# A change to a kernel

A Trainium2 kernel in raw Bass. Each change is traced through the code before it is run; then its result is given, and at the end why.

## The inputs

From the reference program:

~~~python
D_MODEL = 1024
BATCH = 1
SEQ = 256
DEPTH = 1
SC_WIDTH = D_MODEL // 4
SC_GROUPS = 4
SC_KERNEL = 3
SB_HEAD_DIM = 64
SB_HEADS = (D_MODEL // 4) // SB_HEAD_DIM
SB_WIDTH = SB_HEADS * SB_HEAD_DIM
SB_BLOCK = 128
SSM_INNER = D_MODEL // 2
SSM_HEAD_DIM = 64
SSM_HEADS = SSM_INNER // SSM_HEAD_DIM
SSM_GROUPS = 2
SSM_STATE = 64
SSM_CONV = 4
SSM_CHUNK = 256
SSM_CONV_DIM = SSM_INNER + 2 * SSM_GROUPS * SSM_STATE
N_BRANCH = 3
FFN_HIDDEN = -(-8 * D_MODEL // (3 * 256)) * 256
NORM_EPS = 1e-6
N_MOD = 6
PROJ_SIZES = (SC_WIDTH, SC_WIDTH, SC_WIDTH,
              SB_WIDTH, SB_WIDTH, SB_WIDTH,
              SSM_INNER, SSM_CONV_DIM, SSM_HEADS,
              D_MODEL, D_MODEL, D_MODEL)
IN_PROJ = sum(PROJ_SIZES)
MIX_WIDTH = D_MODEL
ATTN_WIDTH = MIX_WIDTH // 2
POOL_WIDTH = MIX_WIDTH - ATTN_WIDTH
N_HEADS = 8
HEAD_DIM = ATTN_WIDTH // N_HEADS
DILATED_BRANCHES = ((128, 1), (512, 4), (2048, 16))
MAX_SPAN = 2048
Q_BLOCK = 128
POOL_WINDOWS = (2, 4, 8, 16)
def setup_inputs(seed=0):
    out = dict(first_inputs(seed))
    for name, value in second_inputs(seed + 1).items():
        if name != "x":
            out[name + "_2"] = value
    return out
def setup_inputs(seed=0):
    import zlib
    import numpy as np
    out = dict(_drawn_inputs(seed))
    spreads = {}
    factors = {'ssm_conv_b': 8.0,
     'ssm_d': 6.394,
     'ssm_norm_w': 4.662,
     'b_ada_2': 5.412,
     'norm1_g_2': 5.341,
     'pool_scale_2': 3.599,
     'norm2_g_2': 3.697}
    for name, (base, spread) in spreads.items():
        noise = np.random.default_rng([zlib.crc32(name.encode()), seed]).standard_normal(out[name].shape)
        drawn = base * np.exp(spread * noise) if base else spread * noise
        out[name] = __import__('jax').numpy.asarray(drawn.astype(out[name].dtype))
    for name, factor in factors.items():
        out[name] = (out[name] * factor).astype(out[name].dtype)
    return out
~~~

## The kernel

This version passes the check below. Parts that the changes do not touch are left out, as marked.

~~~python
from collections import deque
from contextlib import ExitStack
import numpy as np
import concourse.bass as bass
from concourse import mybir
ALU = mybir.AluOpType
ACT = mybir.ActivationFunctionType
F32 = mybir.dt.float32
F32R = mybir.dt.float32r
U32 = mybir.dt.uint32
X = mybir.AxisListType.X
P = 128
D = 1024
T = 256
NT = T // P
KC = D // P
UNIT = 2048
RING = 3
FB = 22
PAIRS = FB // 2
# ... lines 21 to 31 left out
ORDER = [("xbc", j) for j in range(3)] + [("sc", j) for j in range(3)] + [("qk", 0), ("qk", 1), ("v", 0)]
ORDER += [("z", 0), ("z", 1)] + [("gl", j) for j in range(12)]
ORDER += [("br", j) for j in range(4)] + [("wo", j) for j in range(4)]
ORDER += [("gu", 0), ("gu", 1)]
for _i in range(1, PAIRS):
    ORDER += [("gu", 2 * _i), ("dn", _i - 1), ("gu", 2 * _i + 1)]
ORDER += [("dn", PAIRS - 1)]
ORDER += [("qk2", j) for j in range(4)] + [("u2", 0), ("u2", 1), ("v2", 0), ("v2", 1)]
ORDER += [("wo2", j) for j in (1, 3, 0, 2)] + [("wq", j) for j in range(8)]
AT = {name: n for n, name in enumerate(ORDER)}
UNITS = len(ORDER)
SPLIT0 = AT["gu", 0]
SPLITS = AT["wo2", 1] - SPLIT0
# ... lines 45 to 47 left out
MOD_FRONT = 28
MOD_READS = [8, 20, 24, 48]
def DONE(kind, j):
    return AT[kind, j] + 1
# ... lines 52 to 65 left out
for _name, _n in (("c", 8), ("c2", 8), ("mod_b", 96), ("g_pre_mix", 8), ("g_pre_ffn", 8), ("g_post_mix", 8),
                  ("g_post_ffn", 8), ("norm1", 8), ("norm2", 8), ("ssm_b", 6), ("ssm_w", 24), ("sc_w", 6),
                  ("ssm_norm", 4), ("pool_scale", 4), ("ssm_d", 4), ("dt_b", 8), ("a_log", 8),
                  ("ident", P), ("tri", P), ("ones", P), ("suffix", P), ("w_dt", 64),
# ... lines 70 to 75 left out
def build(nc, stream, mod_w, small, x, band, final_g, experts, out):
    with ExitStack() as ctx:
# ... lines 78 to 107 left out
        diag = sb("diag", D)
# ... lines 109 to 113 left out
        cols = sb("cols", 64)
        stat = sb("stat", 64)
        dtb = sb("dtb", 192)
        ps = ctx.enter_context(nc.psum_tensor("ps", [P, 8, 512], F32))
        BM, BX = 2, 7
# ... lines 119 to 125 left out
        def c_(name, a=0, b=None):
            lo, hi = SMALL[name]
            return sm[:, lo + a:(hi if b is None else lo + b)]
        slot = [cut(ring, s * UNIT, UNIT) for s in range(RING)]
        gates = cut(gate_area, 0, 24, T)
        scratch_at, held_at = SMALL["suffix"][0], SMALL["count"][1] - UNIT
        query_w = [cut(mod_ring, n * UNIT, UNIT) for n in range(2)] + [cut(gate_area, n * UNIT, UNIT) for n in range(3)]
        query_w += [sm[:, held_at:held_at + UNIT], cut(areaA, 6144, UNIT), cut(areaB, 6144, UNIT)]
        row = ([cut(areaB, r * UNIT, UNIT) for r in range(3)] + slot + [spare[:, :]]
               + [query_w[0], mT_flat[:, :]] + query_w[1:] + [hT_flat[:, :]])
        def mod_place(m):
            if 2 <= m < 5:
                return cut(gate_area, (m - 2) * UNIT, UNIT)
            if 5 <= m < MOD_EARLY:
                return cut(areaB, (m - 5) * UNIT, UNIT)
            return cut(mod_ring, (m % 2) * UNIT, UNIT)
        def early_bank(j):
            return (BM, BX, BM, BM)[j]
# ... lines 144 to 150 stand in the diff
            return mod_in[m % 2], 16 * ((m - MOD_EARLY) // 2 + 1)
        xbc_raw = cut(areaA, 0, 6, T + 3)
        xbc = cut(areaA, 1554, 6, T)
        sc = cut(areaA, 3090, 6, T)
        cx = cut(areaA, 4626, 2, T + 2)
        ya = cut(areaA, 5142, 2, T)
        qk = cut(areaA, 5654, 4, T)
        v1 = cut(areaA, 6678, NT, T)
        zg = cut(areaA, 7190, 4, T)
        sbl = cut(areaB, 0, 4, 384)
        sba = cut(areaB, 1536, 4, 384)
        decay = cut(areaB, 3072, 8, 384)
        a_rep = cut(areaB, 6144, 16, P)
        x_tok = cut(areaB, 8192, NT, 512)
        yb = cut(areaB, 9216, 2, T)
        yc = cut(areaB, 0, 4, T)
# ... lines 167 to 174 left out
        qk2 = cut(areaA, 0, 8, T)
# ... lines 176 to 183 left out
        diag2 = mod_sum[:, 4 * T:4 * T + D]
# ... lines 185 to 192 left out
        final_row = diag[:, :]
# ... lines 194 to 220 left out
        diag_ready, row_mm, row_ready = sem("diag_ready"), sem("row_mm"), sem("row_ready")
# ... lines 222 to 234 left out
        silu_done, hid_ready, hid_step = sem("silu_done"), sem("hid_ready"), sem("hid_step")
# ... lines 236 to 252 left out
        mod_in = [sem("mod_in0"), sem("mod_in1")]
        mod_early_in = [sem(f"mod_early_in{n}") for n in range(MOD_EARLY)]
        mod_summed, mod_used, mod_read = sem("mod_summed"), sem("mod_used"), sem("mod_read")
# ... lines 256 to 258 left out
        class Steps:
            def __init__(self, eng, s):
                self.eng, self.s, self.n = eng, s, 0
            def __call__(self, ins):
                ins.then_inc(self.s, 1)
# ... lines 264 to 268 left out
        def _(sp):
            n_c, n_late = SMALL["c2"][1], SMALL["pool_w"][0]
            sp.dma_start(sm[:, 0:n_c], small[:, 0:n_c]).then_inc(c_in, 16)
            def load_pair(j):
                for m in (2 * j, 2 * j + 1):
                    sp.dma_start(mod_place(m), mod_w[m]).then_inc(mod_arrived(m)[0], 16)
# ... lines 275 to 286 left out
            def load(i, s, split):
                if split:
                    sp.wait_ge(lo_dve, RING * i + (s - RING + 1 - SPLIT0))
                    sp.wait_ge(lo_pool, RING * i + (s - RING + 1 - SPLIT0))
                else:
                    sp.wait_ge(unit_done, RING * i + (s - RING + 1))
                sp.dma_start(slot[s], stream[bass.ds(RING * i + s, 1)].rearrange("o p n -> p (o n)"))\
                    .then_inc(w_in[s], 16)
            edge, edge2 = (SPLIT0 + RING) // RING, (SPLIT0 + SPLITS + RING) // RING
            with sp.Fori(1, edge) as i:
                for s in range(RING):
                    load(i, s, False)
            for s in range(RING):
                load(edge, s, RING * edge + s >= SPLIT0 + RING)
            with sp.Fori(edge + 1, edge2) as i:
                for s in range(RING):
                    load(i, s, True)
            assert RING * edge2 == SPLIT0 + SPLITS + RING
            def load_query(h):
                sp.dma_start(query_w[h], stream[AT["wq", h]]).then_inc(query_in[h], 16)
            sp.dma_start(spare[:, :], stream[AT["wo2", 2]]).then_inc(wo2_in, 16)
            sp.wait_ge(mod_summed, MODS)
# ... lines 309 to 325 left out
        def _(pe):
            mm = nc.tensor.matmul
            def arrived(kind, j):
                u = AT[kind, j]
# ... lines 330 to 337 left out
            def mod_sum_over_partitions(m, columns=None):
                for b in range(2):
                    if m < MOD_EARLY and not columns:
                        at = 8 * (m % 2) + 2 * (m // 2) + b
                        o = ps[:, early_bank(m // 2), at:at + 1]
                    else:
                        o = columns[b] if columns else ps[:, BM, 2 * m + b:2 * m + b + 1]
                    at = T * sum_place(m) + b * P
                    last = mm(o, mod_sum[:, at:at + P], c_("ones", 0, 1),
                              start=True, stop=True)
                last.then_inc(mod_used, 1)
            def mod_units(*ms):
                for m in ms:
                    pe.wait_ge(mod_summed, m + 1)
                    if m in MOD_READS:
                        pe.wait_ge(mod_read, MOD_EARLY // 2 + MOD_READS.index(m))
                    elif m in (4, 6):
                        pe.wait_ge(mod_read, (1, 3)[m // 2 - 2])
                    mod_sum_over_partitions(m)
            def gemm_T(w, bank, rhs, new=None):
                for b in range(2):
                    for k in range(KC):
# ... lines 360 to 362 left out
                        last = mm(ps[:, bank, b * T:(b + 1) * T], w[:, at:at + P], rhs[:, k, :],
                                  start=(k == 0), stop=(k == KC - 1))
                return last
            def parts(kind, j):
                u = AT[kind, j]
                pe.wait_ge(lo_dve, u - SPLIT0 + 1)
                pe.wait_ge(lo_pool, u - SPLIT0 + 1)
# ... lines 370 to 375 left out
            def gemm3_T(w, bank):
                for b in range(2):
                    for k in range(KC):
                        at = (b * KC + k) * P
                        last = mm3(ps[:, bank, b * T:(b + 1) * T], [v[:, at:at + P] for v in w],
# ... lines 381 to 388 left out
                return n % 2
            def proj_T(kind, j):
                w = arrived(kind, j)
                gemm_T(w, bank_free(), hT).then_inc(unit_done, 1)
            def transposes(n):
                for t in range(NT):
                    pe.wait_ge(xn_ready, NT * n + t + 1)
                    for k in range(KC):
                        last = nc.tensor.transpose(ps[:, B3 + k // 2, (k % 2) * T + t * P:(k % 2) * T + (t + 1) * P],
                                                   xn[:, t, k * P:(k + 1) * P], c_("ident"))
                        if t == NT - 1 and k % 2:
                            last.then_inc(x_T, 1)
            def hT_chunk(n, k):
                if n == 0:
                    pe.wait_ge(hT_act, k + 1)
                elif k >= 4:
# ... lines 405 to 415 stand in the diff
                    broadcast_half(n, h)
            def wide(kind, j, lhs):
                w = arrived(kind, j)
                bank = B3 + 2 * (j // 2)
                for t in range(NT):
                    for k in range(4):
                        kk = 4 * (j % 2) + k
                        last = mm(ps[:, bank + t, :], lhs[:, kk, t * P:(t + 1) * P], w[:, 512 * k:512 * k + 512],
                                  start=(kk == 0), stop=(kk == KC - 1))
                last.then_inc(unit_done, 1)
            pe.wait_ge(small_in, 16)
            mod_units(0, 1)
            transposes(0)
            def xbc_part(j, *ks):
                w = arrived("xbc", j)
                for b in range(2):
                    for k in ks:
                        pe.wait_ge(hT_act, k + 1)
                        at = (b * KC + k) * P
                        last = mm(ps[:, (0, 1, BX)[j], b * T:(b + 1) * T], w[:, at:at + P], hT[:, k, :],
# ... lines 436 to 439 left out
            mod_units(2, 3)
            xbc_part(0, 2, 3)
            mod_units(4, 5)
# ... lines 443 to 445 left out
            mod_units(6, 7)
# ... lines 447 to 454 left out
            for t in range(NT):
                for k in range(KC):
                    last = mm(ps[:, BX, 8 * t:8 * t + 8], hT[:, k, t * P:(t + 1) * P],
# ... lines 458 to 464 left out
            bank = bank_free()
            for t in range(NT):
                for k in range(KC):
                    last = mm(ps[:, bank, t * T:(t + 1) * T], hT[:, k, t * P:(t + 1) * P], w[:, k * T:(k + 1) * T],
# ... lines 469 to 483 left out
            for j in range(12):
                proj_T("gl", j)
                if j in (0, 3, 10):
                    mod_units(*range(8 + 4 * (0, 3, 10).index(j), 12 + 4 * (0, 3, 10).index(j)))
                if j == 2:
                    pe.wait_ge(sb_lk, 1)
                    for h in range(4):
                        sb_scores(h, 0, False)
                        mm(ps[:, B3 + h, P:T], c_("ones"), sbl[:, h, T:T + P], start=False, stop=False)
# ... lines 493 to 496 left out
                if j in (3, 4):
# ... lines 498 to 501 left out
                    for b in range(4):
                        last = nc.tensor.transpose(ps[:, BX, b * P:(b + 1) * P], xbc[:, b, t * P:(t + 1) * P],
                                                   c_("ident"))
                    last.then_inc(xs_T, 1)
                if j == 5:
                    pe.wait_ge(a_ready, 1)
                    pe.wait_ge(x_tok_ready, NT)
                    acs = ps[:, BX, 0:16]
                    mm(acs[:, 0:8], c_("tri"), dtb[:, 16:24], start=True, stop=True)
                    mm(acs[:, 8:16], c_("ones"), dtb[:, 16:24], start=True, stop=False)
                    mm(acs[:, 8:16], c_("tri"), dtb[:, 24:32], start=False, stop=True).then_inc(acs_col_mm, 1)
                if j == 6:
# ... lines 514 to 516 left out
                    for h in range(4):
                        r = slice(64 * (h % 2), 64 * (h % 2) + 64)
                        o = ps[r, BX, (h // 2) * T:(h // 2) * T + T]
# ... lines 520 to 548 left out
                if j == 9:
                    pe.wait_ge(ysq_ready, 1)
                    pe.wait_ge(sb_y, 1)
                    for g in range(2):
                        for b in range(2):
                            last = mm(ps[:, BX, g * T:(g + 1) * T], c_("ones"), ysq[:, 2 * g + b, :], start=(b == 0),
# ... lines 555 to 577 left out
            broadcast_half(0, 0)
            wide("wo", 1, mT)
            broadcast_half(0, 1)
# ... lines 581 to 599 left out
            mod_units(*range(20, 24))
            tile_transposes(1, 1)
            def gate_up(j, bank):
                gemm3_T(parts("gu", j), bank).then_inc(unit_done, 1)
# ... lines 604 to 614 left out
                        last.then_inc(y_tile, 1)
                last.then_inc(unit_done, 1)
            def first_two(kind, new):
                both = (parts(kind, 0), parts(kind, 1))
                for k in (0, 4, 1, 5, 2, 6, 3, 7):
                    hT_chunk(new, k)
                    for j, w in enumerate(both):
                        for b in range(2):
                            at = (b * KC + k) * P
                            last = mm3(ps[:, j, b * T:(b + 1) * T], [v[:, at:at + P] for v in w],
                                       [v[:, k, :] for v in hT_parts], k == 0 and b == 0, k == KC - 1,
                                       skip_group_check=True)
                        if k == KC - 1:
                            last.then_inc(unit_done, 1)
            first_two("gu", 1)
            pe.wait_ge(hid_ready, 1)
            gate_up(2, 0)
# ... lines 632 to 637 stand in the diff
                    u0 = AT["gu", 4] + n
                    pe.wait_ge(lo_dve, 3 * i + (u0 - SPLIT0 + 1 - 6))
                    pe.wait_ge(lo_pool, 3 * i + (u0 - SPLIT0 + 1 - 6))
                    return w_hi[u0 % RING], w_lo[u0 % RING]
                w = parts_of(0)
# ... lines 643 to 662 stand in the diff
                pe.wait_ge(evac, 23 + j - 1)
                gemm3_T(w, j % 2).then_inc(unit_done, 1)
            def token_part(kind, j, t, bank):
                w = parts(kind, j)
                for k in range(4):
                    kk = 4 * j + k
                    last = mm3(ps[:, bank, :], [v[:, kk, t * P:(t + 1) * P] for v in hT_parts],
                               [v[:, 512 * k:512 * k + 512] for v in w], kk == 0, kk == KC - 1)
                return last
            def att_scores(b):
                pe.wait_ge(evac, 27)
                if b:
                    pe.wait_ge(at_read, b)
                for n in range(4):
                    h = 4 * b + n
                    r = slice(64 * (h % 2), 64 * (h % 2) + 64)
                    q, k = qk2[r, h // 2, :], qk2[r, 4 + h // 2, :]
# ... lines 680 to 695 left out
            def att_values(b):
# ... lines 697 to 701 left out
                for n in range(4):
                    h = 4 * b + n
                    r = slice(64 * (h % 2), 64 * (h % 2) + 64)
                    o = ps[r, BX, (n // 2) * T:(n // 2) * T + T]
# ... lines 706 to 715 left out
            broadcast_half(2, 0)
            att_scores(1)
            broadcast_half(2, 1)
            pe.wait_ge(mod_read, MOD_EARLY // 2 + 3)
            token_part("v2", 0, 0, BM)
# ... lines 721 to 728 left out
            pe.wait_ge(row_ready, 6)
            token_part("v2", 0, 1, BX).then_inc(unit_done, 1)
# ... lines 731 to 736 left out
            token_part("v2", 1, 0, BM)
            token_part("v2", 1, 1, BX).then_inc(unit_done, 1)
# ... lines 739 to 778 left out
            def first_scores(t):
                for p in range(2):
                    last = mm(ps[:, BM, (2 * t + p) * P:(2 * t + p + 1) * P],
# ... lines 782 to 789 left out
            broadcast_half(3, 0)
            wo2_part(2, 1).then_inc(unit_done, 1)
            broadcast_half(3, 1)
            broadcast_half(4, 0)
            broadcast_half(4, 1)
# ... lines 795 to 799 left out
            def sub_scores(h):
                pe.wait_ge(evac, 31 + h + 1)
                if h in (1, 3):
                    pe.wait_ge(row_ready, 10 if h == 1 else 12)
                if h >= 2:
                    pe.wait_ge(s_ready, h - 1)
                for t in range(NT):
                    for p in range(2):
                        last = mm(ps[:, (BM, BX)[h % 2], (2 * t + p) * P:(2 * t + p + 1) * P],
# ... lines 809 to 829 left out
            for h in range(1, HEADS):
# ... lines 831 to 834 left out
                if h == 3:
                    pe.wait_ge(s_ready, 2)
                    broadcast_half(5, 0)
                    expert_sums(n, n + 3)
                    broadcast_half(5, 1)
# ... lines 840 to 846 left out
        def _(act):
# ... lines 848 to 874 left out
            def hT_part(n):
                for k in range(KC if n == 0 else 4):
                    act.wait_ge(x_T, KC // 2 * n + (k // 2 + 1 if n == 0 else 2 * (k // 4) + 2))
                    src = transposed(n, k)
                    act.wait_ge(col_ready, 2 * (k // 2) + 2 if n == 0 else (8, 10, 11, 15)[n])
                    scale, bias = (cols[:, c + k:c + k + 1] for c in (16 * n, 16 * n + 8))
                    A(by_tile(hT[:, k, :]), src, ACT.Identity, scale=scale, bias=bias).then_inc(hT_act, 1)
                    if n in (1, 2):
                        A(by_tile(hT_h[:, k, :]), src, ACT.Identity, scale=scale, bias=bias).then_inc(hTh_act, 1)
            def hT_tile(t):
                act.wait_ge(col_ready, 15)
                for k in range(KC):
                    act.wait_ge(x_T, KC // 2 * (3 + t) + 2 * (k // 4) + 2)
                    A(hT[:, k, t * P:(t + 1) * P], ps[:, B3 + t + 2 * (k // 4), (k % 4) * P:(k % 4 + 1) * P],
                      ACT.Identity, scale=cols[:, 48 + k:49 + k], bias=cols[:, 56 + k:57 + k]).then_inc(hT_act, 1)
            def copy_out(kind, j, dst, func=ACT.Identity, scale=1.0, bank=0, w=512):
                act.wait_ge(unit_done, DONE(kind, j))
                src = ps[:, bank, :].rearrange("p (b t) -> p b t", b=2)
                A(dst, src, func, scale=scale).then_inc(evac, 1)
            def split_hi(u, i=0):
                act.wait_ge(w_in[u % RING], i * 16 + 16 * (u // RING + 1))
# ... lines 896 to 904 stand in the diff
            gate_halves = [gate_row[:, 0:512], gate_row[:, 512:1024]]
            act.wait_ge(c_in, 16)
            A(cols[:, 48:64], c_("c", 0, 16), ACT.Silu).then_inc(c_silu, 1)
            act.wait_ge(x_in, 16)
            squares(0, [x_sb[:, t, :] for t in range(NT)], [xn[:, t, :] for t in range(NT)])
            square_root(0, 2)
            act.wait_ge(small_in, 16)
            A(dtb[:, 32:40], c_("a_log"), ACT.Exp).then_inc(a_exp, 1)
            hT_part(0)
            n = 0
            for j in range(3):
                copy_out("xbc", j, xbc_raw[:, 2 * j:2 * j + 2, 3:], bank=(0, 1, BX)[j])
                n += 1
            for j in range(3):
                copy_out("sc", j, sc[:, 2 * j:2 * j + 2, :], bank=n % 2)
                n += 1
# ... lines 921 to 924 left out
            for j in range(2):
                copy_out("qk", j, qk[:, 2 * j:2 * j + 2, :], scale=(0.125 if j == 0 else 1.0), bank=n % 2)
                n += 1
            copy_out("v", 0, v1, bank=n % 2)
# ... lines 929 to 939 left out
            for j in range(2):
                copy_out("z", j, zg[:, 2 * j:2 * j + 2, :], func=ACT.Silu, bank=n % 2)
                n += 1
            for j in range(12):
                copy_out("gl", j, gates[:, 2 * j:2 * j + 2, :], func=ACT.Sigmoid, bank=n % 2)
                n += 1
                if j in (3, 4):
                    act.wait_ge(xs_T, j - 2)
                    A(x_tok[:, j - 3, :], ps[:, BX, :], ACT.Identity).then_inc(x_tok_ready, 1)
# ... lines 949 to 951 left out
                if j == 6:
                    act.wait_ge(sb_out, 1)
                    A(yb, ps[:, BX, :].rearrange("p (b t) -> p b t", b=2), ACT.Identity).then_inc(sb_y, 1)
# ... lines 955 to 962 left out
            row_copy(0, gate_halves)
            act.wait_ge(merged, 4)
            split_hi(SPLIT0)
            A(stat[:, 46:47], c_("ones", 0, 1), ACT.Sqrt)
# ... lines 967 to 978 left out
            x_square_root(1, 1)
            split_hi(SPLIT0 + 1)
            hT_part(1)
            split_hi(SPLIT0 + 2)
            for f in range(2):
                act.wait_ge(unit_done, DONE("gu", f))
                A(sg[:, f, :], ps[:, f, 0:T], ACT.Silu).then_inc(silu_done, 1)
                split_hi(SPLIT0 + 3 + f)
            with act.Fori(1, PAIRS) as i:
                for f in range(2):
                    act.wait_ge(unit_done, 3 * i + (AT["gu", 2 + f] - 3 + 1))
                    act.wait_ge(hid_ready, 2 * i + (f - 1))
                    A(sg[:, f, :], ps[:, f, 0:T], ACT.Silu).then_inc(silu_done, 1)
                    if f == 0:
                        split_hi(SPLIT0 + 5 - 3, i)
                        split_hi(SPLIT0 + 6 - 3, i)
# ... lines 995 to 1001 stand in the diff
                y_square(2, 0, b)
            y_square_root(2, 0)
            act.wait_ge(unit_done, DONE("dn", PAIRS - 1))
            for b in range(2):
                y_square(2, 1, b)
            y_square_root(2, 1)
            x_squares(2, 0)
            x_squares(2, 1)
            x_square_root(2, 0)
            x_square_root(2, 1)
            split_hi(AT["qk2", 2])
            hT_part(2)
            for j in range(4):
                copy_out("qk2", j, qk2[:, 2 * j:2 * j + 2, :], bank=j % 2)
                split_hi(AT["qk2", 3] + j)
            split_hi(AT["v2", 1])
            def token_major(kind, dst, banks):
                act.wait_ge(unit_done, DONE(kind, 1))
                for t in range(NT):
                    A(dst[:, t, :], ps[:, banks[t], :], ACT.Identity).then_inc(evac, 1)
# ... lines 1022 to 1027 left out
            def pT_copy(b):
# ... lines 1029 to 1032 left out
                A(pT, flat_ps[:, at:at + 1536].rearrange("p (a b) -> p a b", a=4), ACT.Identity).then_inc(at_pT, 1)
            def o_copy(b):
                act.wait_ge(at_pv, b + 1)
                A(mT[:, 2 * b:2 * b + 2, :], ps[:, BX, :].rearrange("p (b t) -> p b t", b=2), ACT.Identity)\
# ... lines 1037 to 1041 left out
            row_copy(2, gate_halves)
            att_exp(1)
            act.wait_ge(pool_mm, 1)
            A(pooled, flat_ps[:, 0:1024].rearrange("p (a b) -> p a b", a=4), ACT.Identity).then_inc(pool_ev, 1)
            pT_copy(0)
            act.wait_ge(pool_out, 1)
            for g in range(4):
                A(pool_T[:, g, :], flat_ps[:, g * T:(g + 1) * T], ACT.Identity,
                  scale=c_("pool_scale", g, g + 1)).then_inc(act_step if g < 3 else pool_y, 1)
            step.n += 3
            token_major("v2", v2, (BM, BX))
# ... lines 1053 to 1055 left out
            A(stat[:, 46:47], c_("ones", 0, 1), ACT.Sqrt)
# ... lines 1057 to 1064 left out
            A(cut(qh[:, 0, :], 0, 2, T)[:, :, 0:P], cut(ps[:, 0, :], 0, 2, T)[:, :, 0:P], ACT.Identity)\
                .then_inc(q_first, 1)
            act.wait_ge(s_first_mm, 1)
            A(score[0][:, 0:T], ps[:, BM, 0:T], ACT.Identity).then_inc(s_first, 1)
            row_copy(3, scale_row)
            row_copy(4, shift_row)
            def score_copy(h):
# ... lines 1072 to 1074 left out
                A(score[h], ps[:, (BM, BX)[h % 2], :], ACT.Identity).then_inc(s_ready, 1)
            def head_copy(h):
# ... lines 1077 to 1079 left out
                A(qh[:, h % 2, :], ps[:, h % 2, :], ACT.Identity).then_inc(evac, 1)
# ... lines 1081 to 1084 left out
            def weigh(n):
# ... lines 1086 to 1092 left out
                step(A(weight, weight, ACT.Identity, scale=gate_h[h % 2][:, t, n % TOPK:n % TOPK + 1]))
# ... lines 1094 to 1096 left out
                A(spread_w[n // FEW % 2][:, n % FEW, :], c_("ident"), ACT.Identity, scale=weight)\
# ... lines 1098 to 1103 left out
            A(cut(qh[:, 0, :], 0, 2, T)[:, :, P:T], cut(ps[:, 0, :], 0, 2, T)[:, :, P:T], ACT.Identity).then_inc(evac, 1)
            act.wait_ge(s_mm, 1)
            A(score[0][:, T:2 * T], ps[:, BM, T:2 * T], ACT.Identity).then_inc(s_ready, 1)
            for n in range(EXPERTS_EACH):
                if n:
                    weigh(n)
                for h in range(1, HEADS):
                    first = ROWS_BEFORE_QUERY[h]
                    if n == first + 2:
                        head_copy(h)
                        if h == 3:
                            half_copy(5, 0, gate_halves[0])
                    if h == 3 and n == first + 5:
                        half_copy(5, 1, gate_halves[1])
# ... lines 1118 to 1128 left out
            A(stat[:, 46:47], c_("ones", 0, 1), ACT.Sqrt)
# ... lines 1130 to 1136 left out
            A(xn[:, 1, 512:], y_tmp[:, 0:512], ACT.Identity, scale=stat[:, 45:46]).then_inc(last_out, 1)
# ... lines 1138 to 1140 left out
        def _(pool):
            def load_mods(m0, m1):
                with pool.Fori(m0 // 2, m1 // 2) as i:
                    for n in range(2):
                        pool.wait_ge(mod_summed, 2 * i + (n - 1))
                        pool.sem_inc(pool_go, 1)
                        pool.dma_start(cut(mod_ring, n * UNIT, UNIT),
                                       mod_w[bass.ds(2 * i + n, 1)].rearrange("o p n -> p (o n)"))\
                            .then_inc(mod_in[n], 16)
            load_mods(MOD_EARLY, MOD_FRONT + 2)
            def load_mod(m, i=0):
                pool.wait_ge(mod_summed, i * 2 + (m - 1))
                pool.sem_inc(pool_go, 1)
                pool.dma_start(cut(mod_ring, (m % 2) * UNIT, UNIT),
                               mod_w[bass.ds(i * 2 + m, 1)].rearrange("o p n -> p (o n)")).then_inc(mod_in[m % 2], 16)
            def split_lo(u, i=0):
                s = u % RING
                pool.wait_ge(hi_ready, i * RING + (u - SPLIT0 + 1))
                nc.gpsimd.tensor_tensor(w_lo[s][:, HALF:], slot[s][:, HALF:], w_hi[s][:, HALF:].bitcast(F32),
                                        ALU.subtract).then_inc(lo_pool, 1)
            def hT_split(n):
                for m, k in enumerate(range(4)):
                    pool.wait_ge(hTh_act, 4 * (n - 1) + m + 1)
                    nc.gpsimd.tensor_tensor(hT_l[:, k, :], hT[:, k, :], hT_h[:, k, :].bitcast(F32),
                                            ALU.subtract).then_inc(hT_lo, 1)
            split_lo(SPLIT0)
            split_lo(SPLIT0 + 1)
            hT_split(1)
# ... lines 1169 to 1182 stand in the diff
                split_lo(u)
            pool.wait_ge(rows_open, 1)
            for n in range(EXPERTS_EACH):
                if n % TOPK == 0:
                    pool.wait_ge(idx_ready, n // TOPK + 1 if n == 0 else n // TOPK + 2)
                if n == 8:
                    pool.wait_ge(idx_ready, 2)
                if n == NT * TOPK:
                    pool.wait_ge(row_mm, 12)
                    pool.dma_start(final_row[:, :], final_g).then_inc(final_in, 16)
                if n == 3:
                    pool.wait_ge(unit_done, DONE("wo2", 3))
                if n == 5:
                    pool.wait_ge(unit_done, DONE("wo2", 0))
                if n == 6:
                    pool.wait_ge(unit_done, DONE("wo2", 2))
# ... lines 1199 to 1204 left out
                pool.indirect_dma_start(row[ROW_OF[n]], None, experts,
                                        bass.IndirectOffsetOnAxis(ap=idx[:, n:n + 1], axis=0))\
                    .then_inc(row_in[ROW_OF[n]], 16)
        @block.vector
        def _(dve):
# ... lines 1210 to 1231 left out
            def gate_y(n, t, b):
                half = slice(512 * b, 512 * b + 512)
                dve.wait_ge(y_sq, 4 * (n - 1) + (2 * t + b if n == 2 else 2 * b + t) + 1)
                V.tensor_tensor(xn[:, t, half], ps[:, B3 + 2 * b + t, :], gate_row[:, half], ALU.mult).then_inc(gated, 1)
            def add_y(n, t):
# ... lines 1237 to 1241 left out
                for b in range(2):
                    half = slice(512 * b, 512 * b + 512)
                    V.scalar_tensor_tensor(out=x_sb[:, t, half], in0=xn[:, t, half], scalar=r, in1=x_sb[:, t, half],
# ... lines 1245 to 1269 left out
            def hT_part(n):
                dve.wait_ge(col_ready, (8, 10, 11, 15)[n])
                for k in range(4, KC):
                    dve.wait_ge(x_T, KC // 2 * n + (k // 2 + 1 if n == 0 else 2 * (k // 4) + 2))
                    src = transposed(n, k)
                    scale, bias = (cols[:, c + k:c + k + 1] for c in (16 * n, 16 * n + 8))
                    ins = V.tensor_scalar(by_tile(hT[:, k, :]), src, scale, bias, ALU.mult, ALU.add)
                    if n in (1, 2):
                        step(ins)
                        step(V.tensor_scalar(by_tile(hT_h[:, k, :]), src, scale, bias, ALU.mult, ALU.add))
                        step.wait()
                        ins = V.tensor_tensor(hT_l[:, k, :], hT[:, k, :], hT_h[:, k, :].bitcast(F32), ALU.subtract)
                    ins.then_inc(hT_dve, 1)
            def mod_products(places, first, vec, wait_for):
                o = [mod_sum[:, n * T:(n + 1) * T] for n in (first, first + 1)]
                for k in range(KC):
                    for n in range(2):
                        w = places[n].rearrange("p (k c) -> p k c", k=KC)[:, k, :]
                        if k == 0:
                            ins = V.tensor_scalar(o[n], w, vec[:, k:k + 1], None, ALU.mult)
                        else:
                            wait_for(1 if k < KC - 1 or n == 0 else 0)
                            ins = V.scalar_tensor_tensor(out=o[n], in0=w, scalar=vec[:, k:k + 1], in1=o[n],
                                                         op0=ALU.mult, op1=ALU.add)
                        if k < KC - 1:
                            yield ins
                        else:
                            ins.then_inc(mod_summed, 1)
            def split_lo(u, i=0):
                s = u % RING
                dve.wait_ge(hi_ready, i * RING + (u - SPLIT0 + 1))
                V.tensor_tensor(w_lo[s][:, 0:HALF], slot[s][:, 0:HALF], w_hi[s][:, 0:HALF].bitcast(F32),
                                ALU.subtract).then_inc(lo_dve, 1)
            def mod_units(m0, m1, between=None):
                for m in range(m0, m1, 2):
                    if m == 0:
                        dve.wait_ge(c_silu, 1)
                    elif m >= 4:
                        dve.wait_ge(mod_used, m - 2 if m < MOD_EARLY else max(MOD_EARLY, m - 6))
                    for n in range(2):
                        dve.wait_ge(*mod_arrived(m + n))
                    vec = cols[:, 48 + 8 * (m // 24):56 + 8 * (m // 24)]
                    for at, ins in enumerate(mod_products([mod_place(m), mod_place(m + 1)], sum_place(m), vec,
                                                          step.wait)):
                        step(ins)
                        if at == 3 and between:
                            between()
            def early_columns(j):
                dve.wait_ge(small_in, 16)
                dve.wait_ge(mod_used, 2 * j + 2)
# ... lines 1320 to 1323 left out
                V.scalar_tensor_tensor(out=cols[:, 2 * j:2 * j + 2], in0=modT[:, 8 + 2 * j:10 + 2 * j], scalar=1.0,
                                       in1=c_("g_pre_mix", 2 * j, 2 * j + 2), op0=ALU.add, op1=ALU.mult)\
                    .then_inc(col_ready, 1)
                V.tensor_copy(cols[:, 8 + 2 * j:10 + 2 * j], modT[:, 2 * j:2 * j + 2]).then_inc(col_ready, 1)
            def modulation(m0, m1):
                dve.wait_ge(mod_used, m1)
                V.tensor_tensor(modT[:, 2 * m0:2 * m1], ps[:, BM, 2 * m0:2 * m1], c_("mod_b", 2 * m0, 2 * m1),
# ... lines 1331 to 1333 left out
            diag3 = diag[:, :].rearrange("p (k n) -> p k n", k=8)
            def spread(n, vec):
# ... lines 1336 to 1339 left out
                V.tensor_tensor(diag2.rearrange("p (k n) -> p k n", k=8) if n == 4 else diag3, ident8,
# ... lines 1341 to 1343 left out
            mod_units(0, 2)
            normalise_input()
            mod_units(2, 4, lambda: early_columns(0))
            mod_units(4, 6, lambda: early_columns(1))
            early_columns(2)
            mod_units(6, 8)
            early_columns(3)
            for k in range(4):
                for b in range(6):
# ... lines 1353 to 1357 left out
                    else:
                        step.wait(5)
                        ins = V.scalar_tensor_tensor(out=xbc[:, b, :], in0=xbc_raw[:, b, k:k + T], scalar=w,
                                                     in1=xbc[:, b, :], op0=ALU.mult, op1=ALU.add)
                        if k < 3:
                            step(ins)
                        else:
                            ins.then_inc(conv_done, 1)
# ... lines 1366 to 1370 left out
            step(V.tensor_tensor(lin.rearrange("p (t h) -> p t h", t=NT),
                                 ps[:, BX, 0:16].rearrange("p (t h) -> p t h", t=NT),
# ... lines 1373 to 1377 left out
            mod_units(8, 10)
# ... lines 1379 to 1414 left out
            mod_units(10, 12)
# ... lines 1416 to 1424 left out
            mod_units(12, 18)
# ... lines 1426 to 1428 left out
            mod_units(18, 20)
            dve.wait_ge(acs_col_mm, 1)
            V.tensor_copy(dtb[:, 176:192], ps[:, BX, 0:16]).then_inc(acs_read, 1)
            mod_units(20, 22)
# ... lines 1433 to 1449 left out
            mod_units(22, 24)
# ... lines 1451 to 1460 left out
            V.tensor_scalar(ysq[:, 0:2, :], ps[:, BX, :].rearrange("p (b t) -> p b t", b=2), 1.0 / (2 * P), EPS, ALU.mult,
# ... lines 1462 to 1465 left out
            for b in range(4):
                ins = V.scalar_tensor_tensor(out=yc[:, b, :], in0=yc[:, b, :], scalar=c_("ssm_norm", b, b + 1),
                                             in1=ysq[:, b // 2, :], op0=ALU.mult, op1=ALU.mult)
                if b < 3:
                    step(ins)
            step.wait()
            ins.then_inc(yc_ready, 1)
# ... lines 1473 to 1476 left out
            step(V.scalar_tensor_tensor(out=cols[:, 16:24], in0=modT[:, 32:40], scalar=1.0, in1=c_("g_pre_ffn"),
                                        op0=ALU.add, op1=ALU.mult))
            V.tensor_copy(cols[:, 24:32], modT[:, 24:32]).then_inc(col_ready, 2)
            mod_units(24, 26)
# ... lines 1481 to 1491 left out
                step.wait()
                V.tensor_tensor(mT[:, 2 * j:2 * j + 2, :], pr[0], pr[2], ALU.add).then_inc(merged, 1)
            mod_units(26, MOD_FRONT)
            split_lo(SPLIT0)
            dve.wait_ge(row_ready, 2)
            gate_y(1, 0, 0)
            gate_y(1, 1, 0)
            residual_and_norm(1)
            split_lo(SPLIT0 + 1)
            hT_part(1)
            def hidden(f, i=0):
                dve.wait_ge(silu_done, i * 2 + (f + 1))
                up = ps[:, f, T:2 * T]
                V.tensor_tensor(hid[:, f, :], sg[:, f, :], up, ALU.mult).then_inc(hid_step, 1)
                V.tensor_tensor(hid_h[:, f, :], sg[:, f, :], up, ALU.mult).then_inc(hid_step, 1)
                dve.wait_ge(hid_step, i * 4 + (2 * f + 2))
# ... lines 1508 to 1513 stand in the diff
            step(V.tensor_tensor(modT[:, 40:48], modT[:, 40:48], c_("g_post_ffn"), ALU.mult))
            step.wait()
# ... lines 1516 to 1536 stand in the diff
            step.wait()
            V.tensor_copy(cols[:, 40:48], modT[:, 48:56]).then_inc(col_ready, 1)
            dve.wait_ge(row_ready, 4)
            gate_y(2, 0, 0)
            residual_and_norm(2)
            hT_part(2)
            spread(2, modT[:, 64:72])
            for u in range(AT["qk2", 2], AT["v2", 1]):
                split_lo(u)
            V.scalar_tensor_tensor(out=modT[:, 80:88], in0=modT[:, 80:88], scalar=1.0, in1=c_("norm2"),
                                   op0=ALU.add, op1=ALU.mult).then_inc(col_ready, 2)
            dve.wait_ge(col_ready, 13)
            V.tensor_copy(cols[:, 48:56], modT[:, 80:88]).then_inc(col_ready, 1)
            V.tensor_copy(cols[:, 56:64], modT[:, 72:80]).then_inc(col_ready, 1)
            def att_logits(b):
                dve.wait_ge(at_s, b + 1)
                if b:
                    dve.wait_ge(at_exp, 8)
                for n in range(4):
                    slope = 2.0 ** (-(4 * b + n + 1))
                    ins = V.scalar_tensor_tensor(out=pexp[:, n, :], in0=c_("dist"), scalar=-8.0 * slope,
                                                 in1=ps[:, B3 + n, 0:384], op0=ALU.mult, op1=ALU.add)
                    if n < 3:
                        step(ins)
                ins.then_inc(at_read, 1)
# ... lines 1562 to 1567 left out
            def att_weights(b):
# ... lines 1569 to 1577 left out
                for t, (lo, hi) in enumerate(((0, P), (P, 384))):
                    ins = V.tensor_tensor(p[:, :, lo:hi], p[:, :, lo:hi],
                                          stat[:, 16 + 4 * t:20 + 4 * t].unsqueeze(2).to_broadcast([P, 4, hi - lo]),
                                          ALU.mult)
                    if t == 0:
                        step(ins)
                step.wait()
                ins.then_inc(at_p, 1)
            att_logits(0)
            split_lo(AT["v2", 1])
# ... lines 1588 to 1594 left out
            def last_attention_residual(t):
                if t == 0:
                    dve.wait_ge(row_ready, 6)
# ... lines 1598 to 1617 left out
            def own(ins):
                ins.then_inc(route_step, 1)
# ... lines 1620 to 1743 left out
            def with_rows(t, n, rows, op):
                dve.wait_ge(row_ready, 2 * n + 2)
                dve.wait_ge(x_T, KC // 2 * (4 + t))
                for b in range(2):
                    half = xn[:, t, 512 * b:512 * b + 512]
                    step(V.tensor_tensor(half, half, rows[b], op))
# ... lines 1750 to 1754 left out
            def last_residual(t, b):
                half = slice(512 * b, 512 * b + 512)
                step(V.tensor_tensor(y_tmp[:, half], ps[:, B3 + 2 * t + b, :], gate_row[:, half], ALU.mult))
                step.wait()
                ins = V.tensor_tensor(x_sb[:, t, half], x_sb[:, t, half], y_tmp[:, half], ALU.add)
                if t == 1 or b == 1:
                    ins.then_inc(res_done, 1)
                else:
                    step(ins)
# ... lines 1764 to 1782 left out
            for n in range(8, EXPERTS_EACH):
# ... lines 1784 to 1789 left out
                if n == EXPERTS_EACH - 12:
                    dve.wait_ge(row_ready, 12)
# ... lines 1792 to 1843 left out
def _constants():
# ... lines 1845 to 1858 left out
    return {
        "ident": p == c, "tri": p <= c, "ones": np.ones((P, P)), "suffix": p >= c,
# ... lines 1861 to 1864 left out
def kernel(**inputs):
# ... lines 1866 to 1877 left out
    hidden = FB * P
    gu = f["w_ffn_in"].reshape(KC, P, 2, FB, P).transpose(3, 1, 2, 0, 4).reshape(FB, P, UNIT)
    w2 = f["w_in_2"]
    kinds = {
# ... lines 1882 to 1886 left out
        "wo": _m_units(f["w_o"]), "gu": gu,
        "dn": f["w_ffn_out"].reshape(PAIRS, 2, P, D).transpose(0, 2, 1, 3).reshape(PAIRS, P, UNIT),
        "qk2": _t_units(w2[:, 0:1024]), "v2": _m_units(w2[:, 1024:1536]), "u2": _m_units(w2[:, 1536:2048]),
        "wo2": _m_units(f["w_out_2"]), "wq": _t_units(f["peer_wq_2"]),
    }
    assert hidden == f["w_ffn_out"].shape[0]
# ... lines 1893 to 1927 left out
~~~

## The check

Each version is built for the chip and then run in the instruction-level simulator with its race detector on. The run must end, and the outputs must be finite and agree with the reference within bounds. A version can fail by a data race, a semaphore race, a deadlock, NaN or inf, wrong values, a read of memory that it has not written, or a refusal by the build. The simulator fills memory that was never written with NaN and refuses most reads of bytes that still belong to an earlier tile.

## Change 1, to the kernel above

~~~diff
--- before.py
+++ after.py
@@ -144,7 +144,7 @@
         def sum_place(m):
             if m < MOD_EARLY:
                 return m % 4
-            return m % 8 if m < MOD_FRONT else m % 2
+            return m % 8 if m < MOD_FRONT + 2 else m % 2
         def mod_arrived(m):
             if m < MOD_EARLY:
                 return mod_early_in[m], 16
@@ -405,11 +405,11 @@
                     pe.wait_ge(hT_dve, 4 * (n - 1) + k - 3)
                 else:
                     pe.wait_ge(hT_lo, 4 * (n - 1) + k + 1)
-            def broadcast_half(n, h):
+            def broadcast_half(n, h, bank=BX):
                 pe.wait_ge(diag_ready, n + 1)
-                if 2 * n + h > 0:
+                if bank == BX and 2 * n + h > 0:
                     pe.wait_ge(row_ready, 2 * n + h)
-                mm(ps[:, BX, :], c_("ones"), (diag2 if n == 4 else diag)[:, 512 * h:512 * h + 512], start=True, stop=True)\
+                mm(ps[:, bank, :], c_("ones"), (diag2 if n == 4 else diag)[:, 512 * h:512 * h + 512], start=True, stop=True)\
                     .then_inc(row_mm, 1)
             def broadcast_row(n):
                 for h in range(2):
@@ -632,6 +632,7 @@
             mod_units(*range(24, MOD_FRONT))
             pe.wait_ge(hid_ready, 2)
             down(parts("dn", 0), True, False)
+            mod_units(MOD_FRONT, MOD_FRONT + 1)
             gate_up(3, 1)
             with pe.Fori(2, PAIRS) as i:
                 def parts_of(n):
@@ -643,20 +644,20 @@
                 pe.wait_ge(hid_ready, 2 * i - 1)
                 gemm3_T(w, 0).then_inc(unit_done, 1)
                 for n in range(2):
-                    pe.wait_ge(mod_summed, 2 * i + (25 + n))
-                    mod_sum_over_partitions(n, [ps[:, BM, bass.ds(4 * i + (48 + 2 * n + b), 1)] for b in range(2)])
+                    pe.wait_ge(mod_summed, 2 * i + (27 + n))
+                    mod_sum_over_partitions(n, [ps[:, BM, bass.ds(4 * i + (52 + 2 * n + b), 1)] for b in range(2)])
                 w = parts_of(1)
                 pe.wait_ge(hid_ready, 2 * i)
                 down(w, False, False)
                 gemm3_T(parts_of(2), 1).then_inc(unit_done, 1)
             broadcast_half(1, 0)
-            mod_units(46, 47)
-            broadcast_half(1, 1)
+            broadcast_half(1, 1, 0)
             pe.wait_ge(hid_ready, FB)
             down(parts("dn", PAIRS - 1), False, True)
             tile_transposes(2, 0)
             tile_transposes(2, 1)
             evacs[0] = 24
+            pe.wait_ge(row_ready, 4)
             first_two("qk2", 2)
             for j in range(2, 4):
                 w = parts("qk2", j)
@@ -896,9 +897,9 @@
                 if u >= SPLIT0 + RING:
                     act.wait_ge(unit_done, i * RING + (u - RING + 1))
                 A(w_hi[u % RING], slot[u % RING], ACT.Identity).then_inc(hi_ready, 1)
-            def half_copy(n, h, half):
+            def half_copy(n, h, half, bank=BX):
                 act.wait_ge(row_mm, 2 * n + h + 1)
-                A(half, ps[:, BX, :], ACT.Identity).then_inc(row_ready, 1)
+                A(half, ps[:, bank, :], ACT.Identity).then_inc(row_ready, 1)
             def row_copy(n, halves):
                 for h in range(2):
                     half_copy(n, h, halves[h])
@@ -995,7 +996,8 @@
                     else:
                         split_hi(SPLIT0 + 7 - 3, i)
             act.wait_ge(gated, 4)
-            row_copy(1, gate_halves)
+            half_copy(1, 0, gate_halves[0])
+            half_copy(1, 1, gate_halves[1], 0)
             A(stat[:, 46:47], c_("ones", 0, 1), ACT.Sqrt)
             act.wait_ge(y_tile, 2)
             for b in range(2):
@@ -1169,14 +1171,16 @@
             split_lo(SPLIT0 + 2)
             split_lo(SPLIT0 + 3)
             split_lo(SPLIT0 + 4)
-            with pool.Fori(1, PAIRS - 1) as i:
+            load_mod(MOD_FRONT + 2)
+            load_mod(MOD_FRONT + 3)
+            with pool.Fori(1, PAIRS - 2) as i:
                 split_lo(SPLIT0 + 5 - 3, i)
-                load_mod(28, i)
-                load_mod(29, i)
+                load_mod(30, i)
+                load_mod(31, i)
                 split_lo(SPLIT0 + 6 - 3, i)
                 split_lo(SPLIT0 + 7 - 3, i)
             pool.dma_start(cut(areaA, 4096, 2048), band).then_inc(band_in, 16)
-            for u in range(AT["dn", PAIRS - 1], AT["qk2", 2]):
+            for u in range(AT["gu", 2 * PAIRS - 2], AT["qk2", 2]):
                 split_lo(u)
             hT_split(2)
             for u in range(AT["qk2", 2], SPLIT0 + SPLITS):
@@ -1508,6 +1512,7 @@
                 V.tensor_tensor(hid_l[:, f, :], hid[:, f, :], hid_h[:, f, :].bitcast(F32), ALU.subtract)\
                     .then_inc(hid_ready, 1)
             split_lo(SPLIT0 + 2)
+            mod_units(MOD_FRONT, MOD_FRONT + 2)
             hidden(0)
             hidden(1)
             modulation(20, 24)
@@ -1516,21 +1521,26 @@
             spread(1, modT[:, 40:48])
             split_lo(SPLIT0 + 3)
             split_lo(SPLIT0 + 4)
-            with dve.Fori(1, PAIRS) as i:
+            def ffn_splits_and_hidden(i, products):
                 split_lo(SPLIT0 + 5 - 3, i)
                 dve.wait_ge(unit_done, 3 * i + (AT["dn", 0] - 3 + 1))
                 hidden(0, i)
-                dve.wait_ge(mod_used, 2 * i + 26)
+                products(i)
+                hidden(1, i)
+                split_lo(SPLIT0 + 6 - 3, i)
+                split_lo(SPLIT0 + 7 - 3, i)
+            def second_mods(i):
+                dve.wait_ge(mod_used, 2 * i + 28)
                 for n in range(2):
-                    dve.wait_ge(mod_in[n], 16 * i + (mod_arrived(26)[1]))
+                    dve.wait_ge(mod_in[n], 16 * i + (mod_arrived(28)[1]))
                 own = [0]
-                for ins in mod_products([mod_place(26), mod_place(27)], sum_place(MOD_FRONT), cols[:, 56:64],
+                for ins in mod_products([mod_place(28), mod_place(29)], sum_place(MOD_FRONT + 2), cols[:, 56:64],
                                         lambda n: dve.wait_ge(mod_step, 14 * i + (own[0] - n - 14))):
                     ins.then_inc(mod_step, 1)
                     own[0] += 1
-                hidden(1, i)
-                split_lo(SPLIT0 + 6 - 3, i)
-                split_lo(SPLIT0 + 7 - 3, i)
+            with dve.Fori(1, PAIRS - 1) as i:
+                ffn_splits_and_hidden(i, second_mods)
+            ffn_splits_and_hidden(PAIRS - 1, lambda i: None)
             modulation(24, 48)
             step(V.scalar_tensor_tensor(out=cols[:, 32:40], in0=modT[:, 56:64], scalar=1.0, in1=c_("norm1"),
                                         op0=ALU.add, op1=ALU.mult))
~~~

### Trace

**1. The diff in order.**
- `sum_place`: mods 28 and 29 move from `mod_sum` places 0 and 1 to places 4 and 5.
- `broadcast_half`: takes a `bank`; the `row_ready` wait applies only for `BX`.
- PE before the loop: `mod_units(28, 29)` after dn 0.
- PE loop: mods shift by 2 (wait `2*i + (27 + n)`, column `4*i + 52 + 2n + b`).
- PE after the loop: `mod_units(46, 47)` goes; the half (1,1) goes to bank 0; a `row_ready` 4 wait is added before `first_two("qk2", 2)`.
- ACT: `half_copy` takes a bank; half (1,1) is read from bank 0.
- Pool: mods 30 and 31 load before the loop; the loop ends one trip earlier; the tail splits start at gu 20.
- DVE: `mod_units(28, 30)` before `hidden(0)`; products run in trips 1 to 9, and trip 10 has none.

**2. Mod numbering.** `MOD_FRONT` = 28 and `PAIRS` = 11. DVE makes 28 and 29 in front, then trip i makes 28+2i and 29+2i: i=1 gives 30, 31; i=5 gives 38, 39; i=9 gives 46, 47. PE trip i consumes 26+2i+n: i=2 takes 30, 31; i=10 takes 46, 47. The waits 31 and 32 at i=2, and 47 and 48 at i=10, are m+1. Columns 4i+52 are 2m, ending at 95. All 48 are covered, and `modulation(24, 48)` finds `mod_used` 48.

**3. `mod_sum` reuse.** Do places 4 and 5 still hold an unread sum when 28 is written? Their last users are 20 and 21. `mod_units` at m=28 waits `mod_used` at max(8, 22) = 22, so both were consumed. `diag2` overlays place 4 onward, but only for `n == 4`, later. In the loop, places 0 and 1 were last used by 24 and 25; trip 1 waits `mod_used` 30. Each later trip waits 2i+28, the previous pair consumed. The DVE loop and the PE's `mod_sum_over_partitions(n, ...)` agree on places 0 and 1.

**4. Loads.** `load_mods(8, 30)` brings 8 to 29. `load_mod(30)` waits `mod_summed` 29, which frees ring half 0; `load_mod(31)` waits 30. In the Pool loop, i=1 loads 32, 33 and i=8 loads 46, 47. The DVE threshold at i=1 is 16 + `mod_arrived(28)[1]` = 16+176 = 192, the twelfth load on each half: mod 30. At i=9 it is 320, mod 46. These match.

**5. Pool splits.** Offsets from `SPLIT0`: gu 2i sits at 3i-1, dn i-1 at 3i, gu 2i+1 at 3i+1. The loop splits 3i+2 to 3i+4; i=8 ends at 28. The tail starts at `AT["gu", 20]`, offset 29. No unit is skipped or repeated.

**6. Could the stricter `mod_used` 30 at trip 1 deadlock?** DVE trip 1 waits for dn 0, then hidden(0,1), then for PE's mods 28 and 29. PE does those right after dn 0, needing only `mod_summed` 30, already raised before `hidden(0)`. PE mod 24 needs `mod_read` 6, given by `modulation(20, 24)` after the first two hidden calls; those need gu 0 and gu 1 only. Pool trip 1 needs `mod_summed` 31, raised by DVE before hidden(1,1), and dn 1 needs Pool's later split. There is no cycle. A middle trip, i=5: PE gu 8 needs `hid_ready` 9, given by DVE trip 4, and mod 36 comes from that same trip. It proceeds.

**7. Bank 0 for half (1,1).** Who used bank 0 last? PE trip 10 writes gu 20 there with `gemm3_T(w, 0)`. Its readers are ACT's `A(sg[:, f, :], ps[:, f, 0:T], ACT.Silu)` at i=10, f=0, and DVE's `hidden(0, 10)`, which reads `up = ps[:, f, T:2 * T]` twice. DVE reaches them only after `unit_done` 30 + (AT["dn", 0] - 2), that is dn 9 complete. Its subtraction then raises `hid_ready` to 21.

**8. Is PE ordered after those reads?** PE trip 10 waits `hid_ready` 19, then `mod_summed` 47 and 48, then `hid_ready` 20, does dn 9, then gu 21 into bank 1. `parts_of(2)` waits `lo_dve` at 30+2 = 32. DVE has 5 splits before the loop and three per trip, so 32 is reached at the end of trip 9. Pool's 32nd split needs `hi_ready` 32, from ACT's trip 9, f=1. None of these lies behind hidden(0,10).

Next comes `broadcast_half(1, 0)`: `diag_ready` 2 was given before the loop, and `row_ready` 2 came from row 0. Then `broadcast_half(1, 1, 0)` has only the same `diag_ready` wait, since `bank == BX` is false. `pe.wait_ge(hid_ready, FB)` stands after it.

**9. Does a removed wait matter?** Formerly `mod_units(46, 47)` stood between the halves and waited `mod_summed` 48, raised in DVE trip 10 after hidden(0,10). Now 48 comes from trip 9, before those reads, and that block is gone. So the matmul with `start=True` over all 512 columns of bank 0 is unordered with both hidden(0,10) reads and the ACT Silu read. The PSUM page states that TensorE writing a bank and quadrant while another engine reads it is a collision, and semaphores must guard it. The length of gu 21 may let the reads finish first in time, but it gives no dependency.

**10. The remaining places.** ACT's half (1,1) waits `row_mm` 4, and the new `row_ready` 4 wait protects bank 0 from qk2. Half (1,0) in `BX` is protected by `row_ready` 2, and the next `BX` broadcast by `row_ready` 4. The band load into `areaA` is issued a trip earlier; the layout lines that would show other users are left out, so it is not judged.

**11. Weighing.** The mod renumbering, loads, splits and deadlock question all close. One fault remains, at the end of the feed-forward loop: PE's half (1,1) write to bank 0 has no wait reaching the readers of gu 20. A detector going by semaphore order should report it on any schedule; wrong values would need a late DVE. The forecast is a data race in PSUM bank 0.

Verdict before the run: it fails with a data race (chance of passing: 6 in 100).

### Result

The version failed with a data race.

~~~text
PsumBankConflict: PSUM bank conflict (core 0): PE WRITE(ps) and the earlier Activation READ(ps) both use PSUM bank 0, partitions 0-31, and nothing orders them: the earlier instruction is Activation instruction #130 and engine PE is only synchronized with Activation instructions through #129.
Prior Instruction I-3167 : ACT Activation wait:S[hid_ready]>=R[Activation_tmp_3164] out=[dt.float32@areaA_set:[[8216, 128], [1, 256]]] in=[dt.float32@ps_set:[[4096, 128], [1, 256]], 0, 1, 0] func=ActivationFunctionType.Silu  update:S[silu_done]++1
Current Instruction I-1437 :  PE Matmult wait:S[diag_ready]>=2 out=[dt.float32@ps_set:[[4096, 128], [1, 512]]] in=[dt.float32@diag_set+512:[[1024, 128], [1, 512]], dt.float32@small_set+480:[[3504, 128], [1, 128]]] start_tensor_calc=True stop_tensor_calc=True tile_size=(128, 128) tile_position=(0, 0)  update:S[row_mm]++1
~~~

## Trying a fix

Steps 7 to 9 found this fault. The message's Activation #130, waiting on hid_ready and raising silu_done, is the bank 0 Silu read; I-1437, waiting diag_ready 2, is broadcast_half(1, 1, 0). The repair needs hid_ready FB - 1, which also covers both DVE reads.

~~~diff
--- before.py
+++ after.py
@@ -652,4 +652,5 @@
                 gemm3_T(parts_of(2), 1).then_inc(unit_done, 1)
             broadcast_half(1, 0)
+            pe.wait_ge(hid_ready, FB - 1)
             broadcast_half(1, 1, 0)
             pe.wait_ge(hid_ready, FB)
~~~

hid_ready 21 follows both products of hidden(0, 10), which wait on silu_done 21, so every reader of gu 20 precedes the write. hidden(0, 10) needs dn 9 and gu 20, both issued earlier on PE, so no cycle forms. The existing row_ready 4 wait guards qk2. The remaining risk is a second fault that the early stop hid, such as the earlier band load into areaA; its neighbours are left out, yet it already overlapped the loop's last trip. Chance of passing: 88 in 100.

The patched version passed the check.

The run confirms that the one added wait orders the bank 0 write and that no second fault stood behind the first; it was not run on a chip. The patch cures the fault. It gives up only the freedom for half (1,1) to start before `hidden(0, 10)` ends; the bank change stays. No other printed place needs mending. The remark on the `areaA` neighbours rests on left-out lines.

## Why change 1 failed

The deciding rule is the PSUM page's, in the Trainium skill: TensorE writing a bank and quadrant while another engine reads it is a collision that hardware does not arbitrate, so semaphores must guard it. Before the change half (1,1) went to `BX`, and the next bank 0 write, `first_two("qk2", 2)`, came after `pe.wait_ge(hid_ready, FB)`.

On a chip. A chip could be harmed if ACT or DVE runs late; the work between makes actual overlap less likely (not run).

The trace in hindsight. The forecast was right, by the right cause. Steps 7 to 9 decided it, and recounting their 19, 20, 21 and `lo_dve` 32 confirms them.

Step 6 is false in "PE gu 8 needs `hid_ready` 9": PE trip 5 runs gu 10, and the wait 2*5-1 = 9 belongs to that unit. The deadlock conclusion is unaffected. Step 6 also relied on left-out lines for `modulation(20, 24)` raising `mod_read`. Step 10 left the earlier band load unjudged; the patched version keeps it and passes the simulator check. That pass also supports the mod renumbering. The message names only the ACT read; the DVE pair follows from the code and was not reported.

To carry over. When a TensorE write to PSUM moves to another bank, find every other engine's last access, read or write, to the quadrants of that bank which it writes, and see that PE's waits reach each one, directly or transitively; later PE work in other banks gives no such order. The accesses that come after the write need the same order behind it, as the `row_mm` and `row_ready` waits give here.
